# Hybrid attention and convolution layer step with routed experts

A Trainium2 kernel in raw Bass, and a series of changes to it. Each change is traced through the code, then its result is given.

The kernel runs one layer over 1024 prompt rows and 8 sample rows, taken as nine row tiles: a first norm, projections, windowed attention beside a gated convolution, an output projection with residual, routed experts and a final norm. Each engine has its own instruction block, with loops written as `Fori` or unrolled in Python. For each of the three row norms, before the projections, before the experts and at the end, the scalar engine squares a tile into the scratch buffer `junk` and accumulates the row sums into a column of `ms[n]`, pool turns that column into `rstd[n]`, and the vector engine scales the rows. Matrix products and transposes go through the eight PSUM banks, and indirect DMAs gather tokens and expert weights. Counted semaphores order the work between engines, and also between instructions of one engine that touch the same buffer.

## The inputs

The reference program's inputs, by name, type and shape:

~~~text
x_prompt: float32 [1, 1024, 1024]
x_sample: float32 [8, 1, 1024]
cache_k_win: float32 [1, 8, 128, 2, 64]
cache_v_win: float32 [1, 8, 128, 2, 64]
state_conv: float32 [1, 8, 2, 512]
norm1_g: float32 [1, 1024]
w_in: float32 [1, 1024, 2304]
conv_w: float32 [1, 3, 512]
sinks: float32 [1, 8]
attn_out_g: float32 [1, 512]
conv_out_g: float32 [1, 512]
w_out: float32 [1, 1024, 1024]
norm2_g: float32 [1, 1024]
w_group: float32 [1, 1024, 4]
b_group: float32 [1, 4]
w_fine: float32 [1, 1024, 16]
b_fine: float32 [1, 16]
w_gate: float32 [1, 16, 1024, 256]
w_up: float32 [1, 16, 1024, 256]
w_down: float32 [1, 16, 256, 1024]
final_g: float32 [1024]
~~~

## The kernel

This version passes the check below. Parts that the changes do not touch are left out, as marked.

~~~python
from contextlib import ExitStack
import concourse.bass as bass
from concourse import mybir
from concourse.bass import ds
P = 128
D = 1024
KC = D // P
SEQ = 1024
NS = 8
NT = SEQ + NS
TILES = SEQ // P
ALLT = TILES + 1
HD = 64
NH = 8
NKV = 2
ATT = NH * HD
AC = ATT // P
CONV = D - ATT
CC = CONV // P
OFF_K = ATT
OFF_V = OFF_K + NKV * HD
OFF_B = OFF_V + NKV * HD
OFF_C = OFF_B + CONV
OFF_H = OFF_C + CONV
QKV = 6
NG = 4
EG = 4
NE = NG * EG
FE = 256
FC = FE // P
NR = NG + NE
SLOT_TILES = (2 * NT + NE * (P - 1)) // P
NB = 3
RUN = NT // NB
WB = 3
EPS = 1e-5
MASKED = -1e30
LOWEST = -3e38
NOWHERE = 999.0
F32 = mybir.dt.float32
I32 = mybir.dt.int32
ALU = mybir.AluOpType
ACT = mybir.ActivationFunctionType
AX = mybir.AxisListType.X
class Steps:
    def __init__(self, eng, sem):
        self.eng, self.sem, self.base, self.n = eng, sem, 0, 0
    def then(self, ins):
        ins.then_inc(self.sem, 1)
        self.n += 1
        self.eng.wait_ge(self.sem, self.base + self.n)
    def loop(self, lo, hi, per, body):
        start = self.n
        with self.eng.Fori(lo, hi) as i:
            self.base = (i - lo) * per
            body(i)
        assert self.n == start + per, f"{self.n - start} steps, not {per}"
        self.base, self.n = 0, start + per * (hi - lo)
def hybrid_layer_step(nc, x_prompt, x_sample, cache_k_win, cache_v_win, state_conv, norm1_g, w_in,
# ... lines 60 to 69 left out
    xn2_d = nc.dram_tensor("xn2_rows", [NT, D], F32, kind="Internal").ap()
    y_d = nc.dram_tensor("y_slots", [SLOT_TILES * P, D], F32, kind="Internal").ap()
    ctx = ExitStack()
    with ctx:
        def sem(name):
            return ctx.enter_context(nc.semaphore(name))
        def sems(name, n):
            return [sem(f"{name}{i}") for i in range(n)]
        def alloc(stack, name, shape, dt=F32):
            return stack.enter_context(nc.sbuf_tensor("b_" + name, shape, dt))
        def sb(name, shape, dt=F32):
            return alloc(ctx, name, shape, dt)
        bank = ctx.enter_context(nc.psum_tensor("banks", [P, 8, 512], F32))
# ... lines 83 to 115 left out
        w_chunk = [alloc(first, f"w_chunk{i}", [P, KC, P]) for i in range(WB)]
        x_in = [alloc(first, f"x_in{i}", [P, D]) for i in range(2)]
        x_sc = [alloc(first, f"x_sc{i}", [P, D]) for i in range(2)]
        qkvT = alloc(first, "qkvT", [P, QKV, NT])
# ... lines 120 to 146 left out
        at_r = alloc(first, "at_r", [P, NH])
        ck = x_in[0][:, :].rearrange("p (n f) -> p n f", n=NS)
        cv = x_in[1][:, :].rearrange("p (n f) -> p n f", n=NS)
        kTs = x_sc[0][:, :].rearrange("p (n t) -> p n t", n=NS)
        qbd = alloc(first, "qbd", [P, NS, NH])
# ... lines 152 to 199 left out
        def carve(n):
            free_at[0] += n
            assert free_at[0] <= KC * NT
            return mixed_flat[:, free_at[0] - n:free_at[0]]
# ... lines 204 to 217 left out
        const_made, const_in, late_const_in, sinks_ready = sem("const_made"), sem("const_in"), sem("late_const_in"), sem("sinks_ready")
        x_arrived = sems("x_arrived", 2)
        ms1_ready, eps1_added, rstd1_ready = sem("ms1_ready"), sem("eps1_added"), sem("rstd1_ready")
        x_scaled, x_turned, xnT_ready = sem("x_scaled"), sem("x_turned"), sem("xnT_ready")
        w_arrived = sems("w_arrived", WB)
# ... lines 223 to 248 left out
        out_stored, rows_stored = sems("out_stored", 2), sem("rows_stored")
        dve_step, act_held, pool_held = sem("dve_step"), sem("act_held"), sem("pool_held")
        ctx.enter_context(nc.allow_non_contiguous_dma(reason="gains and sinks are a few KB"))
        block = ctx.enter_context(nc.Block())
        def rows_of(t):
            return NS if isinstance(t, int) and t == TILES else P
        def cols(t):
            return slice(t * P, t * P + rows_of(t)) if isinstance(t, int) else ds(t * P, P)
        def col(t, n=1):
            return slice(t, t + n) if isinstance(t, int) else ds(t, n)
        @block.sync
        def _(sp):
            def load_x(t, k):
                n = rows_of(t)
                src = x_smp if n == NS else xp[cols(t), :]
                sp.dma_start(x_in[k][0:n, :], src).then_inc(x_arrived[k], 16)
            def load_w(buf, c0):
                sp.dma_start(w_chunk[buf][:, :, :], w_in_v[:, :, ds(c0, P)]).then_inc(w_arrived[buf], 16)
            def load_wq(j):
                for g in range(NKV):
                    sp.dma_start(w_chunk[j % WB][:, :, g * HD:(g + 1) * HD],
                                 w_in_v[:, :, (4 * g + j) * HD:(4 * g + j + 1) * HD]).then_inc(w_arrived[j % WB], 16)
# ... lines 271 to 286 left out
            def x_pair(i):
                for k in range(2):
                    sp.wait_ge(x_scaled, 2 * i + (k - 1))
                    load_x(2 * i + k, k)
            with sp.Fori(1, TILES // 2) as i:
                x_pair(i)
            sp.wait_ge(x_scaled, TILES - 1)
# ... lines 294 to 302 left out
            load_w(2, OFF_V)
            with sp.Fori(0, CC) as i:
                for x, off in enumerate((OFF_H, OFF_C, OFF_B)):
                    sp.wait_ge(run_done, i * (3 * NB) + NB * (QKV + x + 1 - WB))
# ... lines 307 to 329 left out
            def store_xn2(t, k):
                sp.wait_ge(xn2_ready, t + 1)
                sp.dma_start(xn2_d[cols(t), :], xn2[k][0:rows_of(t), :]).then_inc(xn2_stored[k], 16)
            with sp.Fori(0, TILES // 2) as i:
                for k in range(2):
                    store_xn2(i * 2 + k, k)
            store_xn2(TILES, 0)
            with sp.Fori(0, SLOT_TILES // 2) as i:
                for k in range(2):
                    u = i * 2 + k
# ... lines 340 to 342 left out
            def store_out(t, k):
                n = rows_of(t)
                dst = y_sample[:, 0, :] if n == NS else y_prompt[0][cols(t), :]
                sp.wait_ge(out_ready, t + 1)
                sp.dma_start(dst, y_sb[k][0:n, :]).then_inc(out_stored[k], 16)
            with sp.Fori(0, TILES // 2) as i:
                for k in range(2):
                    store_out(i * 2 + k, k)
# ... lines 351 to 355 left out
        def _(pool):
            made = Steps(pool, const_made)
            def select(out, in_, pattern, base, cm, fill, op=ALU.is_ge):
                made.then(pool.affine_select(out=out, in_=in_, compare_op=op, fill=fill, base=base,
                                             pattern=pattern, channel_multiplier=cm))
            def iota(out, pattern, base, cm):
                made.then(pool.iota(out, pattern=pattern, base=base, channel_multiplier=cm,
                                    allow_small_or_imprecise_dtypes=True))
# ... lines 364 to 366 left out
            made.then(pool.memset(exponent[:, :], -0.5))
            def rsqrt(n, t, ready, added, out_ready_, rows):
                pool.wait_ge(ready, t + 1)
                pool.sem_inc(pool_held, 1)
                pool.tensor_tensor(ms[n][0:rows, col(t)], ms[n][0:rows, col(t)], epsilon[0:rows, :], ALU.add).then_inc(added, 1)
                pool.wait_ge(added, t + 1)
                pool.sem_inc(pool_held, 1)
                pool.tensor_tensor(rstd[n][0:rows, col(t)], ms[n][0:rows, col(t)], exponent[0:rows, 0:1], ALU.pow).then_inc(out_ready_, 1)
            with pool.Fori(0, TILES) as t:
                rsqrt(0, t, ms1_ready, eps1_added, rstd1_ready, P)
            rsqrt(0, TILES, ms1_ready, eps1_added, rstd1_ready, NS)
            made.then(pool.memset(ones[:, :], 1.0))
            select(earlier[:, :], ones[:, :], [[1, P]], -1, -1, 0.0)
# ... lines 380 to 395 left out
            made.then(pool.memset(valid[:, :], 1.0))
            select(valid[:, :], valid[:, :], [[-P, ALLT]], NT - 1, -1, 0.0)
            made.then(pool.memset(nowhere[:, :, :], 0.0))
            select(nowhere[:, :, :], nowhere[:, :, :], [[0, 2], [-P, ALLT]], NT - 1, -1, NOWHERE)
            iota(iota_row[:, :], [[1, P]], 0, 0)
            iota(iota_p[:, :], [[0, 1]], 0, 1)
            iota(steps128[:, :], [[P, ALLT]], 0, 0)
            iota(token_no[:, :], [[P, ALLT]], 0, 1)
            assert made.n == CONST_ALL, made.n
            def at_power(t):
                pool.wait_ge(at_ms_ready, t + 1)
                pool.tensor_tensor(at_r[:, :], at_ms[:, :], exponent[:, 0:NH], ALU.pow).then_inc(at_r_ready, 1)
            def conv_power(i):
                pool.wait_ge(cms_ready, i + 1)
                pool.tensor_tensor(crs[:, :], cms[:, :], exponent[:, :], ALU.pow).then_inc(crs_ready, 1)
            at_power(0)
            at_power(1)
            with pool.Fori(1, CC) as i:
                at_power(i * 2)
                conv_power(i - 1)
                at_power(i * 2 + 1)
            conv_power(CC - 1)
            pool.wait_ge(s_ms_ready, 1)
            pool.tensor_tensor(s_r[:, :], s_ms[:, :], exponent[0:NH, 0:NS], ALU.pow).then_inc(s_r_ready, 1)
            with pool.Fori(0, TILES) as t:
                rsqrt(1, t, ms2_ready, eps2_added, rstd2_ready, P)
            rsqrt(1, TILES, ms2_ready, eps2_added, rstd2_ready, NS)
            def at_row(idx):
                return bass.IndirectOffsetOnAxis(ap=idx, axis=0)
            def gather_x_gu(u, k):
                pool.tensor_copy(tok_i[k][:, :], slot_tok[:, col(u)]).then_inc(tok_staged, 1)
                pool.tensor_copy(wrow_i[k][:, :], w_row[:, col(u)]).then_inc(tok_staged, 1)
                pool.wait_ge(tok_staged, u * 2 + 2)
                pool.sem_inc(pool_held, 1)
                pool.indirect_dma_start(xg[k], None, xn2_d, at_row(tok_i[k][:, :])).then_inc(x_gathered[k], 16)
                pool.indirect_dma_start(w_gu[k][:, 0, :, :].rearrange("p c f -> p (c f)"), None, w_gate_rows,
                                        at_row(wrow_i[k][:, :])).then_inc(gu_gathered[k], 16)
                pool.indirect_dma_start(w_gu[k][:, 1, :, :].rearrange("p c f -> p (c f)"), None, w_up_rows,
                                        at_row(wrow_i[k][:, :])).then_inc(gu_gathered[k], 16)
            def gather_dn(u, k):
                pool.indirect_dma_start(w_dn[k][:, :, :].rearrange("p c f -> p (c f)"), None, w_down_rows,
                                        at_row(wrow_i[k][:, :])).then_inc(dn_gathered[k], 16)
            pool.wait_ge(slots_ready, 1)
            pool.wait_ge(xn2_stored[0], 16 * (TILES // 2 + 1))
            pool.wait_ge(xn2_stored[1], 16 * (TILES // 2))
            for k in range(2):
                gather_x_gu(k, k)
                gather_dn(k, k)
            with pool.Fori(1, SLOT_TILES // 2) as i:
                for k in range(2):
                    u = i * 2 + k
                    pool.wait_ge(dn_gathered[k], i * 16)
                    pool.wait_ge(xg_turned, u - 1)
                    pool.wait_ge(h_done, u - 1)
                    pool.sem_inc(pool_held, 1)
                    gather_x_gu(u, k)
                    pool.wait_ge(y_done, u * 2 - 2)
                    pool.sem_inc(pool_held, 1)
                    gather_dn(u, k)
            def gather_pair(t, k, rows):
                pool.tensor_copy(pair_a[k][:, :], slot_i[:, 0, col(t)]).then_inc(pair_staged, 1)
                pool.tensor_copy(pair_b[k][:, :], slot_i[:, 1, col(t)]).then_inc(pair_staged, 1)
                pool.wait_ge(pair_staged, t * 2 + 2)
                pool.sem_inc(pool_held, 1)
                for dst, idx in zip(pair_rows[k], (pair_a[k], pair_b[k])):
                    pool.indirect_dma_start(dst[0:rows, :], None, y_d, at_row(idx[0:rows, :])).then_inc(pair_gathered[k], 16)
            pool.wait_ge(y_stored[0], 16 * (SLOT_TILES // 2))
            pool.wait_ge(y_stored[1], 16 * (SLOT_TILES // 2))
            gather_pair(0, 0, P)
            gather_pair(1, 1, P)
            for t, _ in enumerate(range(2)):
                rsqrt(2, t, ms3_ready, eps3_added, rstd3_ready, P)
            with pool.Fori(1, TILES // 2) as i:
                for k in range(2):
                    t = i * 2 + k
                    pool.wait_ge(x3_ready, t - 1)
                    pool.sem_inc(pool_held, 1)
                    gather_pair(t, k, P)
                    rsqrt(2, t, ms3_ready, eps3_added, rstd3_ready, P)
            pool.wait_ge(x3_ready, TILES - 1)
            gather_pair(TILES, 0, NS)
            rsqrt(2, TILES, ms3_ready, eps3_added, rstd3_ready, NS)
        @block.scalar
        def _(act):
            def squares(n, t, src, ready, rows):
                if not isinstance(t, int) or t >= 1:
                    act.wait_ge(ready, t)
                    act.sem_inc(act_held, 1)
                act.activation(junk[0:rows, :], src, ACT.Square, scale=D ** -0.5,
                               accum_out=ms[n][0:rows, col(t)]).then_inc(ready, 1)
            for k in range(2):
                act.wait_ge(x_arrived[k], 16)
                squares(0, k, x_in[k][:, :], ms1_ready, P)
            with act.Fori(1, TILES // 2) as i:
                for k in range(2):
                    act.wait_ge(x_arrived[k], i * 16 + 16)
                    squares(0, i * 2 + k, x_in[k][:, :], ms1_ready, P)
            act.wait_ge(x_arrived[0], 16 * (TILES // 2 + 1))
            squares(0, TILES, x_in[0][0:NS, :], ms1_ready, NS)
            def projection_out(m, dst):
                for n in range(NB):
                    act.wait_ge(run_done, m * NB + (n + 1))
                    act.copy(dst[:, n * RUN:(n + 1) * RUN], bank[:, 5 + n, 0:RUN]).then_inc(run_out, 1)
            for m in range(QKV):
                projection_out(m, qkvT[:, m, :])
            def exps(t, k):
                act.wait_ge(nm_ready, t + 1)
                for h in range(NH):
                    act.activation(prob[k][:, h, :], prob[k][:, h, :], ACT.Exp, bias=nm[k][:, h:h + 1],
                                   accum_out=den[k][:, h:h + 1])
                act.wait_ge(sd_ready, t + 1)
                act.activation(es[k][:, :], sd[k][:, :], ACT.Exp).then_inc(exp_ready, 1)
            def probs_out(t, k):
                if not isinstance(t, int) or t >= 1:
                    act.wait_ge(pv_done, t)
                for q in range(4):
                    act.wait_ge(p_turned, t * 4 + (q + 1))
                    act.copy(pTs[:, 2 * q:2 * q + 2, :, :].rearrange("p a b c -> p (a b c)"), bank[:, 2 + q % 2, :]).then_inc(pT_ready, 1)
            exps(0, 0)
            def pair(i, last=False):
                t0 = i * 2
                probs_out(t0, 0)
                exps(t0 + 1, 1)
                if not isinstance(i, int) or i >= 1:
                    act.wait_ge(u_ready, i)
                projection_out(i * 3 + QKV, hcb[:, 0, :])
                projection_out(i * 3 + (QKV + 1), hcb[:, 1, :])
                probs_out(t0 + 1, 1)
                if not last:
                    exps(t0 + 2, 0)
                if not isinstance(i, int) or i >= 1:
                    act.wait_ge(sq_ready, i)
                projection_out(i * 3 + (QKV + 2), hcb[:, 2, :])
            pair(0)
            with act.Fori(1, CC - 1) as i:
                pair(i)
            pair(CC - 1, True)
            act.wait_ge(ck_turned, 1)
            act.copy(kTs, bank[:, 0:2, :].rearrange("p b (n t) -> p (b n) t", t=P)).then_inc(kTs_ready, 1)
            act.wait_ge(s_shifted, 1)
            act.activation(s_p, s_sc, ACT.Exp).then_inc(s_exp_ready, 1)
            act.activation(s_es[:, :], s_es[:, :], ACT.Exp).then_inc(s_exp_ready, 1)
            def stage(t, k):
                n = rows_of(t)
                if not isinstance(t, int) or t >= 2:
                    act.wait_ge(out_done, t - 1)
                act.sem_inc(act_held, 1)
                act.copy(mix_st[k][:, :, 0:n], mixedT[:, :, cols(t)]).then_inc(mix_staged, 1)
            def norm2(t, k):
                n = rows_of(t)
                act.wait_ge(x2_ready, t + 1)
                squares(1, t, x2[0:n, t, :] if isinstance(t, int) else x2[:, ds(t, 1), :].rearrange("p o d -> p (o d)"), ms2_ready, n)
                act.wait_ge(xn2_turned, t + 1)
                act.copy(xn2T[:, :, 0:n], bank[:, 4:6, :].rearrange("p b (c t) -> p (b c) t", t=P)[:, :, 0:n]).then_inc(xn2T_ready, 1)
            act.wait_ge(s_mixed, 2)
            stage(0, 0)
            for t in range(2):
                stage(t + 1, (t + 1) % 2)
                norm2(t, t % 2)
            with act.Fori(1, TILES // 2 - 1) as i:
                for k in range(2):
                    stage(i * 2 + (k + 1), (k + 1) % 2)
                    norm2(i * 2 + k, k)
            for t in range(TILES - 2, ALLT):
                if t < TILES:
                    stage(t + 1, (t + 1) % 2)
                norm2(t, t % 2)
            act.wait_ge(r_shifted, 2)
            act.activation(r4[4][:, :, :], r4[4][:, :, :], ACT.Exp).then_inc(r_exp_ready, 1)
            act.activation(r9[5][:, :], r9[5][:, :], ACT.Exp).then_inc(r_exp_ready, 1)
            def x_out(u, k):
                act.wait_ge(xg_turned, u + 1)
                act.copy(xgT[k], bank[:, 0:2, :].rearrange("p b (c t) -> p (b c) t", t=P)).then_inc(xgT_ready, 1)
            def silus(u, k):
                act.wait_ge(h_done, u + 1)
                act.activation(silu[k][:, :], bank[:, 2 + k, 0:FE], ACT.Silu).then_inc(silu_ready, 1)
            def hid_out(u, k):
                act.wait_ge(hid_turned, u + 1)
                act.copy(hidT[k][:, :, :], bank[:, 4, 0:FE].rearrange("p (c t) -> p c t", c=FC)).then_inc(hidT_ready, 1)
            def y_out(u, k):
                if not isinstance(u, int) or u >= 2:
                    act.wait_ge(y_stored[k], u // 2 * 16 if isinstance(u, int) else (u - k) * 8)
                act.wait_ge(y_done, u * 2 + 1)
                act.copy(y_sb[k][:, 0:512], bank[:, 5, :]).then_inc(y_left_ready, 1)
            def tile(u, k):
                hid_out(u, k)
                if not isinstance(u, int) or u + 1 < SLOT_TILES:
                    silus(u + 1, 1 - k)
                if not isinstance(u, int) or u + 2 < SLOT_TILES:
                    x_out(u + 2, k)
                y_out(u, k)
            x_out(0, 0)
            silus(0, 0)
            x_out(1, 1)
            tile(0, 0)
            tile(1, 1)
            with act.Fori(1, SLOT_TILES // 2 - 1) as i:
                for k in range(2):
                    tile(i * 2 + k, k)
            tile(SLOT_TILES - 2, 0)
            tile(SLOT_TILES - 1, 1)
            def norm3(t):
                n = rows_of(t)
                act.wait_ge(x3_ready, t + 1)
                squares(2, t, x2[0:n, t, :] if isinstance(t, int) else x2[:, ds(t, 1), :].rearrange("p o d -> p (o d)"), ms3_ready, n)
            norm3(0)
            with act.Fori(1, TILES) as t:
                norm3(t)
            norm3(TILES)
        @block.tensor
        def _(pe):
            def late(t, least=1):
                return not isinstance(t, int) or t >= least
            def turn_x(t, k):
                n = rows_of(t)
                pe.wait_ge(x_scaled, t + 1)
                if late(t, 2):
                    pe.wait_ge(xnT_ready, t - 1)
                for c in range(KC):
                    mm = pe.transpose(bank[:, 2 * k + c // 4, (c % 4) * P:(c % 4) * P + n], x_sc[k][0:n, c * P:(c + 1) * P], ident[0:n, 0:n])
                mm.then_inc(x_turned, 1)
            pe.wait_ge(const_made, 2)
            for t in range(2):
                turn_x(t, t)
            with pe.Fori(1, TILES // 2) as i:
                for k in range(2):
                    turn_x(i * 2 + k, k)
            turn_x(TILES, 0)
            pe.wait_ge(hist_arrived, 16)
            for c in range(CC):
                mm = pe.transpose(bank[:, 4, c * 2 * NS:(c + 1) * 2 * NS], hist[:, c * P:(c + 1) * P], ident[0:2 * NS, 0:2 * NS])
            mm.then_inc(hist_turned, 1)
            def project(m, buf, arrived):
                pe.wait_ge(w_arrived[buf], arrived)
                for n in range(NB):
                    if late(m):
                        pe.wait_ge(run_out, m * NB + (n + 1 - NB))
                    for c in range(KC):
                        mm = pe.matmul(bank[:, 5 + n, 0:RUN], w_chunk[buf][:, c, :], xnT[:, c, n * RUN:(n + 1) * RUN],
                                       start=c == 0, stop=c == KC - 1)
                    mm.then_inc(run_done, 1)
            pe.wait_ge(xnT_ready, ALLT)
            for m in range(QKV):
                project(m, m % WB, (32, 32, 32, 64, 48, 48)[m])
            pe.wait_ge(run_out, NB * QKV)
            for b in range(TILES):
                mm = pe.transpose(bank[:, b // 4, (b % 4) * P:(b % 4 + 1) * P], qkvT[:, 5, b * P:(b + 1) * P], ident[:, :])
            mm.then_inc(v_turned, 1)
            pe.wait_ge(hist_ready, 1)
            pe.transpose(bank[:, 4, 0:P], qkvT[:, 4, SEQ - P:SEQ], ident[:, :])
            for j in range(2):
                mm = pe.transpose(bank[0:NS, 4, (1 + j) * P:(2 + j) * P], qkvT[:, 4 + j, SEQ:NT], ident[:, :])
            mm.then_inc(kv_turned, 1)
            def scores(t):
                for half in range(2):
                    pe.wait_ge(staged, t * 2 + 2)
                    if late(t) or half:
                        pe.wait_ge(scores_read, t * 2 + half)
                    for j in range(2):
                        for g in range(NKV):
                            mm = pe.matmul(bank[:, g, j * 2 * P:(j + 1) * 2 * P], qs[g * HD:(g + 1) * HD, 2 * half + j, :],
                                           kb[g * HD:(g + 1) * HD, :], start=True, stop=True)
                    mm.then_inc(scores_done, 1)
            def weigh(t, k):
                pe.wait_ge(exp_ready, t + 1)
                for q in range(4):
                    if late(t) or q >= 2:
                        pe.wait_ge(pT_ready, t * 4 + (q - 1))
                    for x in range(2):
                        for c in range(2):
                            mm = pe.transpose(bank[:, 2 + q % 2, (2 * x + c) * P:(2 * x + c + 1) * P],
                                              prob[k][:, 2 * q + x, c * P:(c + 1) * P], ident[:, :])
                    mm.then_inc(p_turned, 1)
                if late(t):
                    pe.wait_ge(atT_ready, t)
                pe.wait_ge(pT_ready, t * 4 + 4)
                for h in range(NH):
                    g = h // 2 % 2
                    for c in range(2):
                        v = v_tok[:, t + c, g * HD:(g + 1) * HD] if isinstance(t, int) else \
                            v_tok[:, :, :].rearrange("p b f -> p (b f)")[:, ds(t * P + (c * P + g * HD), HD)]
                        mm = pe.matmul(bank[:, 4, h * HD:(h + 1) * HD], pTs[:, h, c, :], v, start=c == 0, stop=c == 1)
                mm.then_inc(pv_done, 1)
            def turn_attention(t):
                pe.wait_ge(at_n_ready, t + 1)
                for c in range(AC):
                    first_h = (c % 2) * 4 + (c // 2) * 2
                    mm = pe.transpose(bank[:, 4, c * P:(c + 1) * P], at_n[:, first_h * HD:first_h * HD + P], ident[:, :])
                mm.then_inc(at_turned, 1)
            last_tokens = NT - P
            def conv_means(i):
                pe.wait_ge(sq_ready, i + 1)
                for t in range(ALLT):
                    at = t * P if t < TILES else last_tokens
                    mm = pe.matmul(bank[:, 2, 2 * t:2 * t + 2], sqT[:, at:at + P], group_mean[:, :], start=True, stop=True)
                mm.then_inc(cms_done, 1)
            def conv_scales(i, t1):
                pe.wait_ge(crs_row_ready, i + 1)
                pe.wait_ge(scores_read, t1 * 2 + 2)
                for t in range(ALLT):
                    out = bank[:, t // 4, (t % 4) * P:(t % 4 + 1) * P] if t < TILES else bank[:, 2, P:2 * P]
                    mm = pe.transpose(out, crs_row[:, t * P:(t + 1) * P], ident[:, :])
                mm.then_inc(crs_turned, 1)
            def pair(i, last=False):
# ... lines 700 to 711 left out
                weigh(t0 + 1, 1)
                if not last:
                    scores(t0 + 2)
                project(i * 3 + (QKV + 2), 2, i * 16 + 64)
# ... lines 716 to 720 left out
            pair(0)
            with pe.Fori(1, CC - 1) as i:
                pair(i)
            pair(CC - 1, True)
# ... lines 725 to 756 left out
            def project_out(t, k):
                n = rows_of(t)
                pe.wait_ge(mix_staged, t + 1)
                if late(t, 2):
                    pe.wait_ge(x2_ready, t - 1)
                for half in range(2):
                    for c in range(KC):
                        mm = pe.matmul(bank[0:n, 2 * k + half, :], mix_st[k][:, c, 0:n], w_o[:, c, half * 512:(half + 1) * 512],
                                       start=c == 0, stop=c == KC - 1)
                mm.then_inc(out_done, 1)
# ... lines 767 to 781 left out
            for t in range(2):
                project_out(t + 1, (t + 1) % 2)
                route(t, t % 2)
            with pe.Fori(1, TILES // 2 - 1) as i:
                for k in range(2):
                    project_out(i * 2 + (k + 1), (k + 1) % 2)
# ... lines 788 to 801 left out
            def turn_tokens(u, k, arrived):
                pe.wait_ge(x_gathered[k], arrived)
                if late(u):
                    pe.wait_ge(xgT_ready, u)
                for c in range(KC):
                    mm = pe.transpose(bank[:, c // 4, (c % 4) * P:(c % 4 + 1) * P], xg[k][:, c * P:(c + 1) * P], ident[:, :])
                mm.then_inc(xg_turned, 1)
            def gate_and_up(u, k, arrived):
                pe.wait_ge(gu_gathered[k], arrived)
                pe.wait_ge(xgT_ready, u + 1)
                if late(u, 2):
                    pe.wait_ge(hid_ready, u - 1)
                for c in range(KC):
                    mm = pe.matmul(bank[:, 2 + k, :].rearrange("p (v f) -> p v f", v=2), xgT[k][:, c, :], w_gu[k][:, :, c, :], start=c == 0, stop=c == KC - 1)
                mm.then_inc(h_done, 1)
            def turn_hidden(u, k):
                pe.wait_ge(hid_ready, u + 1)
                if late(u):
                    pe.wait_ge(hidT_ready, u)
                for c in range(FC):
                    mm = pe.transpose(bank[:, 4, c * P:(c + 1) * P], hid[k][:, c, :], ident[:, :])
                mm.then_inc(hid_turned, 1)
            def down(u, k, arrived):
                pe.wait_ge(dn_gathered[k], arrived)
                pe.wait_ge(hidT_ready, u + 1)
                for half in range(2):
                    if late(u):
                        pe.wait_ge((y_left_ready, y_right_ready)[half], u)
                    for c in range(FC):
                        mm = pe.matmul(bank[:, 5 + half, :], hidT[k][:, c, :], w_dn[k][:, c, half * 512:(half + 1) * 512],
                                       start=c == 0, stop=c == FC - 1)
                    mm.then_inc(y_done, 1)
            def tile(u, i, k):
                turn_hidden(u, k)
                if late(u + 1, 0) and not (isinstance(u, int) and u + 1 >= SLOT_TILES):
                    gate_and_up(u + 1, 1 - k, (i + k) * 32 + 32)
                if not (isinstance(u, int) and u + 2 >= SLOT_TILES):
                    turn_tokens(u + 2, k, i * 16 + 32)
                down(u, k, i * 16 + 16)
# ... lines 841 to 844 left out
            tile(1, 0, 1)
            with pe.Fori(1, SLOT_TILES // 2 - 1) as i:
                for k in range(2):
                    tile(i * 2 + k, i, k)
# ... lines 849 to 851 left out
        def _(dve):
            st = Steps(dve, dve_step)
            def bc(ap, n):
                return ap.unsqueeze(2).broadcast_to([ap.shape[0], ap.shape[1], n])
            def late(t, least=1):
                return not isinstance(t, int) or t >= least
            dve.wait_ge(const_in, 16 * 10)
            st.then(dve.tensor_scalar(nsink[:, :], sink_in[:, :], -1.0, None, ALU.mult))
            st.then(dve.tensor_scalar(nsink_s[:, :], sink_in_s[:, :], -1.0, None, ALU.mult))
            def scale_x(t, k):
                n = rows_of(t)
                if late(t, 2):
                    dve.wait_ge(x_turned, t - 1)
                dve.wait_ge(rstd1_ready, t + 1)
                dve.tensor_scalar(x_sc[k][0:n, :], x_in[k][0:n, :], rstd[0][0:n, col(t)], None, ALU.mult).then_inc(x_scaled, 1)
            def xT_out(t, k):
                n = rows_of(t)
                dve.wait_ge(x_turned, t + 1)
                dve.tensor_tensor(xnT[:, :, cols(t)], bank[:, 2 * k:2 * k + 2, :].rearrange("p b (c t) -> p (b c) t", t=P)[:, :, 0:n],
                                  bc(g1[:, :], n), ALU.mult).then_inc(xnT_ready, 1)
            scale_x(0, 0)
            scale_x(1, 1)
            xT_out(0, 0)
            with dve.Fori(1, TILES // 2) as i:
                for k in range(2):
                    scale_x(i * 2 + k, k)
# ... lines 878 to 896 left out
            def stage(t):
                if late(t):
                    dve.wait_ge(scores_done, t * 2)
                dve.tensor_scalar(qs[:, :, :], qkvT[:, 0:4, cols(t)], HD ** -0.5, None, ALU.mult).then_inc(staged, 1)
                at = 4 * NT - P + t * P if isinstance(t, int) else t * P + (4 * NT - P)
                dve.tensor_scalar(kb[:, :], kT_flat[:, ds(at, 2 * P)], 1.0, None, ALU.mult).then_inc(staged, 1)
            def soften(t, k):
                mask = band_mask[:, t, :] if isinstance(t, int) else band_mask[:, ds(t, 1), :].rearrange("p o c -> p (o c)")
                for half in range(2):
                    dve.wait_ge(scores_done, t * 2 + (half + 1))
# ... lines 907 to 925 left out
            def attention_out(t):
                dve.wait_ge(at_turned, t + 1)
                dve.tensor_tensor(mixedT[:, 0:AC, cols(t)], bank[:, 4, :].rearrange("p (c t) -> p c t", t=P), bc(ga[:, :], P), ALU.mult).then_inc(atT_ready, 1)
            def taps(i):
                dve.wait_ge(run_out, i * (3 * NB) + NB * (QKV + 2))
                cwi = cwg[:, i, :] if isinstance(i, int) else cwg[:, ds(i, 1), :].rearrange("p o j -> p (o j)")
                st.then(dve.tensor_scalar(cw[:, :], cwi, 1.0, None, ALU.mult))
                dve.tensor_tensor(uT[:, 2:2 + NT], hcb[:, 0, :], hcb[:, 1, :], ALU.mult).then_inc(u_ready, 1)
                dve.wait_ge(u_ready, i + 1)
                st.then(dve.tensor_scalar(zT[:, 0:SEQ], uT[:, 0:SEQ], cw[:, 0:1], None, ALU.mult))
                for j in (1, 2):
                    st.then(dve.scalar_tensor_tensor(out=zT[:, 0:SEQ], in0=uT[:, j:j + SEQ], scalar=cw[:, j:j + 1], in1=zT[:, 0:SEQ],
                                                     op0=ALU.mult, op1=ALU.add))
                h = (histT[:, i, :] if isinstance(i, int) else histT[:, ds(i, 1), :].rearrange("p o n -> p (o n)")).rearrange("p (n j) -> p n j", j=2)
                z = zT[:, SEQ:NT]
                st.then(dve.tensor_scalar(z, h[:, :, 0], cw[:, 0:1], None, ALU.mult))
                st.then(dve.scalar_tensor_tensor(out=z, in0=h[:, :, 1], scalar=cw[:, 1:2], in1=z, op0=ALU.mult, op1=ALU.add))
                st.then(dve.scalar_tensor_tensor(out=z, in0=uT[:, 2 + SEQ:2 + NT], scalar=cw[:, 2:3], in1=z, op0=ALU.mult, op1=ALU.add))
                last = u_last[:, i, :] if isinstance(i, int) else u_last[:, ds(i, 1), :].rearrange("p o n -> p (o n)")
                st.then(dve.tensor_scalar(last, uT[:, SEQ:2 + NT], 1.0, None, ALU.mult))
            def gated(i):
                dve.wait_ge(run_out, i * (3 * NB) + NB * (QKV + 3))
                st.then(dve.tensor_tensor(zT[:, :], zT[:, :], hcb[:, 2, :], ALU.mult))
                dve.tensor_tensor(sqT[:, 0:NT], zT[:, :], zT[:, :], ALU.mult).then_inc(sq_ready, 1)
            def conv_rstd(i):
                dve.wait_ge(cms_done, i + 1)
                dve.tensor_scalar(cms[:, :], bank[:, 2, 0:2 * ALLT], EPS, None, ALU.add).then_inc(cms_ready, 1)
                dve.wait_ge(crs_ready, i + 1)
                dve.tensor_copy(crs_row[:, :].rearrange("p (m d) -> p m d", d=HD), bc(crs[:, :], HD)).then_inc(crs_row_ready, 1)
            def conv_out(i):
                dve.wait_ge(crs_turned, i + 1)
                at = mixedT[:, AC + i, :] if isinstance(i, int) else mixedT[:, ds(i + AC, 1), :].rearrange("p o t -> p (o t)")
                dve.scalar_tensor_tensor(out=at[:, 0:SEQ].rearrange("p (b t) -> p b t", b=2), in0=bank[:, 0:2, :], scalar=cw[:, 3:4],
                                         in1=zT[:, 0:SEQ].rearrange("p (b t) -> p b t", b=2), op0=ALU.mult, op1=ALU.mult).then_inc(conv_ready, 1)
                dve.scalar_tensor_tensor(out=at[:, SEQ:NT], in0=bank[:, 2, 2 * P - NS:2 * P], scalar=cw[:, 3:4], in1=zT[:, SEQ:NT],
                                         op0=ALU.mult, op1=ALU.mult).then_inc(conv_ready, 1)
            def pair(i, last=False):
# ... lines 963 to 969 left out
                attention_out(t0)
                if not last:
                    stage(t0 + 2)
                    soften(t0 + 2, 0)
# ... lines 974 to 1021 left out
            def x2_of(t):
                return x2[0:rows_of(t), t, :] if isinstance(t, int) else x2[:, ds(t, 1), :].rearrange("p o d -> p (o d)")
            def residual(t, k, free):
                n = rows_of(t)
# ... lines 1026 to 1033 left out
                dve.wait_ge(routed, t + 1)
                lt = logits[0:n, t, :] if isinstance(t, int) else logits[:, ds(t, 1), :].rearrange("p o r -> p (o r)")
                dve.tensor_tensor(lt, bank[0:n, 7, 0:NR], b_r[0:n, :], ALU.add).then_inc(logits_ready, 1)
            residual(0, 0, 0)
            residual(1, 1, 0)
            with dve.Fori(1, TILES // 2) as i:
                for k in range(2):
                    residual(i * 2 + k, k, i * 16)
            residual(TILES, 0, 16 * (TILES // 2))
            dve.wait_ge(logits_ready, ALLT)
            def first_of_max(vals, top, hot, a, b):
                st.then(dve.tensor_reduce(top, vals, AX, ALU.max))
                st.then(dve.tensor_tensor(a, vals, bc(top, EG), ALU.is_equal))
                st.then(dve.tensor_tensor(a, a, rev4[:, :, :], ALU.mult))
                st.then(dve.tensor_reduce(b, a, AX, ALU.max))
                st.then(dve.tensor_tensor(hot, a, bc(b, EG), ALU.is_equal))
# ... lines 1050 to 1059 left out
            def picked(k, hot):
                st.then(dve.tensor_tensor(pick[:, k, :, :].rearrange(g_e, g=NG), hot_g.unsqueeze(3).broadcast_to([P, ALLT, NG, EG]),
                                          hot.unsqueeze(2).broadcast_to([P, ALLT, NG, EG]), ALU.mult))
                st.then(dve.tensor_tensor(pick[:, k, :, :], pick[:, k, :, :], bc(valid[:, :], NE), ALU.mult))
# ... lines 1064 to 1122 left out
            def hidden(u, k):
                dve.wait_ge(silu_ready, u + 1)
                qc = "p (q c) -> p q c"
                dve.scalar_tensor_tensor(out=hid[k][:, :, :].rearrange("p c q -> p q c"), in0=bank[:, 2 + k, FE:2 * FE].rearrange(qc, c=FC),
                                         scalar=slot_gate[:, col(u)], in1=silu[k][:, :].rearrange(qc, c=FC), op0=ALU.mult, op1=ALU.mult).then_inc(hid_ready, 1)
            def y_out(u, k):
                if late(u, 2):
                    dve.wait_ge(y_stored[k], u // 2 * 16 if isinstance(u, int) else (u - k) * 8)
                dve.wait_ge(y_done, u * 2 + 2)
                dve.tensor_copy(y_sb[k][:, 512:D], bank[:, 6, :]).then_inc(y_right_ready, 1)
# ... lines 1133 to 1136 left out
            y_out(1, 1)
            with dve.Fori(1, SLOT_TILES // 2 - 1) as i:
                hidden(i * 2 + 1, 1)
                y_out(i * 2, 0)
# ... lines 1141 to 1145 left out
            def add_pair(t, k, arrived):
                n = rows_of(t)
                dve.wait_ge(pair_gathered[k], arrived)
                st.then(dve.tensor_tensor(x2_of(t), x2_of(t), pair_rows[k][0][0:n, :], ALU.add))
                dve.tensor_tensor(x2_of(t), x2_of(t), pair_rows[k][1][0:n, :], ALU.add).then_inc(x3_ready, 1)
            def last_norm(t, k, free):
                n = rows_of(t)
                dve.wait_ge(rstd3_ready, t + 1)
                if late(t, 2):
                    dve.wait_ge(out_stored[k], free)
                dve.scalar_tensor_tensor(out=y_sb[k][0:n, :], in0=x2_of(t), scalar=rstd[2][0:n, col(t)], in1=gf[0:n, :],
                                         op0=ALU.mult, op1=ALU.mult).then_inc(out_ready, 1)
# ... lines 1158 to 1163 left out
            def sum_pair(i):
                for k in range(2):
                    add_pair(i * 2 + k, k, i * 32 + 32)
                    last_norm(i * 2 + k, k, i * 16)
# ... lines 1168 to 1170 left out
CONST_ALL = 28
_INS = ["x_prompt", "x_sample", "cache_k_win", "cache_v_win", "state_conv", "norm1_g", "w_in", "conv_w", "sinks",
        "attn_out_g", "conv_out_g", "w_out", "norm2_g", "w_group", "b_group", "w_fine", "b_fine", "w_gate", "w_up",
        "w_down", "final_g"]
_OUTS = [(1, SEQ, D), (NS, 1, D), (1, 1, P, NKV, HD), (1, 1, P, NKV, HD), (1, 1, 2, CONV),
         (1, NS, P, NKV, HD), (1, NS, P, NKV, HD), (1, NS, 2, CONV)]
def kernel(**inputs):
    import numpy as _np
    import concourse.bacc as _bacc
    from concourse import mybir as _mybir
    from concourse.bass_utils import run_bass_kernel_spmd as _run
    nc = _bacc.Bacc("TRN2", target_bir_lowering=False, num_devices=1)
    arrays, args = {}, []
    for name in _INS:
        a = _np.ascontiguousarray(inputs[name])
        arrays[f"in_{name}_dram"] = a
        args.append(nc.dram_tensor(f"in_{name}_dram", a.shape, _mybir.dt.from_np(a.dtype), kind="ExternalInput").ap())
    for i, shape in enumerate(_OUTS):
        args.append(nc.dram_tensor(f"out_{i}_dram", shape, _mybir.dt.float32, kind="ExternalOutput").ap())
# ... lines 1190 to 1193 left out
~~~

## The check

Each version is built for the chip and then run in the instruction-level simulator with its race detector on. The run must end, and the outputs must be finite and agree with the reference within bounds. A version can fail by a data race (a PSUM bank conflict among them), a semaphore race, a deadlock, NaN or inf, wrong values, a read of memory that it has not written, or a refusal by the build. The simulator fills memory that was never written with NaN and refuses most reads of bytes that still belong to an earlier tile.

## Change 1, to the kernel above

~~~diff
--- before.py
+++ after.py
@@ -478,15 +478,11 @@
         @block.scalar
         def _(act):
             def squares(n, t, src, ready, rows):
-                if not isinstance(t, int) or t >= 1:
-                    act.wait_ge(ready, t)
-                    act.sem_inc(act_held, 1)
+                act.wait_ge(ready, t)
+                act.sem_inc(act_held, 1)
                 act.activation(junk[0:rows, :], src, ACT.Square, scale=D ** -0.5,
                                accum_out=ms[n][0:rows, col(t)]).then_inc(ready, 1)
-            for k in range(2):
-                act.wait_ge(x_arrived[k], 16)
-                squares(0, k, x_in[k][:, :], ms1_ready, P)
-            with act.Fori(1, TILES // 2) as i:
+            with act.Fori(0, TILES // 2) as i:
                 for k in range(2):
                     act.wait_ge(x_arrived[k], i * 16 + 16)
                     squares(0, i * 2 + k, x_in[k][:, :], ms1_ready, P)
@@ -598,8 +594,7 @@
                 n = rows_of(t)
                 act.wait_ge(x3_ready, t + 1)
                 squares(2, t, x2[0:n, t, :] if isinstance(t, int) else x2[:, ds(t, 1), :].rearrange("p o d -> p (o d)"), ms3_ready, n)
-            norm3(0)
-            with act.Fori(1, TILES) as t:
+            with act.Fori(0, TILES) as t:
                 norm3(t)
             norm3(TILES)
         @block.tensor
~~~

The change makes `squares` wait on `ready` and increment `act_held` at every tile, and moves the peeled first Square calls of the first norm and of `norm3` into loops that start at 0. Two things are to be checked: whether the waits on `ready`, `x_arrived` and `x3_ready` in each loop's first pass ask for counts that get posted, and whether every Square's write to `junk` follows the one before it.

Pass `i = 0` waits for `x_arrived[0]` and `x_arrived[1]` at `i * 16 + 16` = 16, the count that one `load_x` posts. `squares` then asks `ms1_ready` for 0 at tile 0, which any count meets, and for 1 at tile 1, which the first Square posts. Pass 0 of `norm3` asks `x3_ready` for 1 and `ms3_ready` for 0. `add_pair` posts that 1 from rows that pool gathers ahead of its first `rsqrt(2, ...)`. No first-pass count depends on the Square it holds back.

Within a norm, Square `t` stands behind `act.wait_ge(ready, t)`, and each post marks a finished Square, so tiles 0 to 8 write `junk` in turn. Between norms the count restarts at 0. There, pool's `rsqrt(0, TILES, ...)` takes `ms1_ready` 9 and, through `rstd1_ready`, `x_scaled` and `xnT_ready`, holds `project`, whose `run_done` holds `projection_out` ahead of `norm2`. Likewise `rsqrt(1, TILES, ...)` takes `ms2_ready` 9 before any token gather, and the gathers hold `turn_tokens` and then `x_out`, ahead of `norm3`. Every Square's write to `junk` follows the previous Square's.

Verdict: it passes the check.

Result: the version passed the check.

## Change 2, to the kernel above

~~~diff
--- before.py
+++ after.py
@@ -597,9 +597,9 @@
             def norm3(t):
                 n = rows_of(t)
                 act.wait_ge(x3_ready, t + 1)
+                act.sem_inc(act_held, 1)
                 squares(2, t, x2[0:n, t, :] if isinstance(t, int) else x2[:, ds(t, 1), :].rearrange("p o d -> p (o d)"), ms3_ready, n)
-            norm3(0)
-            with act.Fori(1, TILES) as t:
+            with act.Fori(0, TILES) as t:
                 norm3(t)
             norm3(TILES)
         @block.tensor
~~~

The change runs `norm3` for tile 0 inside the loop, which now starts at 0, and adds an `act_held` increment after the wait on `x3_ready`. Two things are to be checked: whether the wait on `ms3_ready` that `squares` issues for a loop index of 0 can be met, and whether each Square reads its tile of `x2` only after `x3_ready` reaches `t + 1`.

Inside the loop `t` is a register, so `not isinstance(t, int)` is true and `squares` issues its wait at every pass. Pass 0 asks `ms3_ready` for 0, which any count meets. Passes 1 to 7 ask for 1 to 7, and the tail call with `TILES` asks for 8. Each Square posts one by `.then_inc(ready, 1)`, so pass `t` finds its `t` posts made by the Squares before it. Every wait on `ms3_ready` can be met.

`add_pair` adds the first gathered row under `st.then`, which waits for that add, and its second add posts `x3_ready`. In `sum_pair`, `last_norm` follows for the same tile and waits for `rstd3_ready` at `t + 1`, which needs `ms3_ready` at `t + 1` through `rsqrt`. In that loop the vector engine thus reaches the next tile only after Square `t`, and the count `t + 1` stands for tile `t` itself. Act keeps `act.wait_ge(x3_ready, t + 1)` ahead of the Square, and the new increment stands behind that wait. Each Square reads finished rows of `x2`.

Verdict: it passes the check.

Result: the version passed the check.

## Change 3, on top of change 1

~~~diff
--- before.py
+++ after.py
@@ -478,13 +478,12 @@
         @block.scalar
         def _(act):
             def squares(n, t, src, ready, rows):
-                act.wait_ge(ready, t)
-                act.sem_inc(act_held, 1)
                 act.activation(junk[0:rows, :], src, ACT.Square, scale=D ** -0.5,
                                accum_out=ms[n][0:rows, col(t)]).then_inc(ready, 1)
             with act.Fori(0, TILES // 2) as i:
                 for k in range(2):
                     act.wait_ge(x_arrived[k], i * 16 + 16)
+                    act.sem_inc(act_held, 1)
                     squares(0, i * 2 + k, x_in[k][:, :], ms1_ready, P)
             act.wait_ge(x_arrived[0], 16 * (TILES // 2 + 1))
             squares(0, TILES, x_in[0][0:NS, :], ms1_ready, NS)
@@ -540,6 +539,7 @@
             def norm2(t, k):
                 n = rows_of(t)
                 act.wait_ge(x2_ready, t + 1)
+                act.sem_inc(act_held, 1)
                 squares(1, t, x2[0:n, t, :] if isinstance(t, int) else x2[:, ds(t, 1), :].rearrange("p o d -> p (o d)"), ms2_ready, n)
                 act.wait_ge(xn2_turned, t + 1)
                 act.copy(xn2T[:, :, 0:n], bank[:, 4:6, :].rearrange("p b (c t) -> p (b c) t", t=P)[:, :, 0:n]).then_inc(xn2T_ready, 1)
~~~

The change removes the `ready` wait and `act_held` increment from `squares`, and puts an `act_held` increment before the call in the first loop and in `norm2`. Two things are to be checked: whether the Squares of `norm3` read `x2` only after `x3_ready` reaches `t + 1`, and whether successive Squares' writes to `junk` are ordered by a completion wait.

`norm3` keeps `act.wait_ge(x3_ready, t + 1)` directly ahead of its call, and `squares` now goes straight to the activation. `add_pair` posts `x3_ready` from its second add into the tile, after waiting for the first through `st.then`. Tile 0 asks for 1 and tile 8 for 9. The reads of `x2` are therefore held.

In the first loop, tile 0's Square goes out after `x_arrived[0]` reaches 16. Act then waits for `x_arrived[1]` at 16, increments `act_held`, and issues tile 1's Square into the same `junk`. The count in `x_arrived[1]` comes from a DMA. The increment is a semaphore operation on act's own sequencer; the Trainium skill's page "PSUM — Partial Sum Buffer" states that such an instruction waits for earlier ones to be dispatched, not to complete. The completion post is `ms1_ready`, and the scalar block has no wait on it left. Tile 1's write to `junk` is thus unordered after tile 0's, which is a data race. The sums in `ms[0]` have a column per tile, so a chip's sums would not change; the check's rule on overlapping writes is what breaks.

Verdict: it fails with a data race.

Result: the version failed with a data race.

~~~text
RaceCondition: Single-core race (core 0)
WRITE(b_junk) without proper synchronization with prior op WRITE(b_junk) which is Activation instruction #1, but this WRITE is only synchronized with Activation instructions through #0.
Prior Instruction I-687 : ACT Activation out=[dt.float32@b_junk_set:[[1024, 128], [1, 1024]], dt.float32@b_ms0_set:R[Activation_tmp_685][[9, 128], [1, 1]]] in=[dt.float32@b_x_in0_set:[[1024, 128], [1, 1024]], 0, 0.03125, 0] func=ActivationFunctionType.Square  update:S[ms1_ready]++1
Current Instruction I-696 : ACT Activation out=[dt.float32@b_junk_set:[[1024, 128], [1, 1024]], dt.float32@b_ms0_set:R[Activation_tmp_694][[9, 128], [1, 1]]] in=[dt.float32@b_x_in1_set:[[1024, 128], [1, 1024]], 0, 0.03125, 0] func=ActivationFunctionType.Square  update:S[ms1_ready]++1
~~~
